# A change to a kernel

A Trainium2 kernel in Tile for eight cores. Each change is traced through the code before it is run; then its result is given, and at the end why.

## The inputs

From the reference program:

~~~python
D_MODEL = 1024
BATCH = 1
SEQ = 512
DEPTH = 1
CHUNK = 64
CONV_WIDTH = 31
CONV_DIM = D_MODEL
RWKV_DIM = D_MODEL
RWKV_HEAD = 64
RWKV_HEADS = RWKV_DIM // RWKV_HEAD
DECAY_LORA = 64
AAA_LORA = 64
GATE_LORA = 128
D_FF = 4 * D_MODEL
N_BRANCH = 2
RMS_EPS = 1e-6
LN_EPS = 1e-5
GN_EPS = 64e-5
RWKV_COLS = 3 * RWKV_DIM + DECAY_LORA + AAA_LORA + GATE_LORA
IN_COLS = 2 * CONV_DIM + RWKV_COLS + N_BRANCH * D_MODEL
kernel_name = 'hybrid_conformer_rwkv7_adaln_block'
_first_inputs = setup_float32
_narrow_inputs = setup_float32
~~~

The reference program's inputs, by name, type and shape, before any split over the cores:

~~~text
x: bfloat16 [1, 512, 1024]
c: bfloat16 [1, 1024]
w_ada: bfloat16 [1, 1024, 6144]
b_ada: bfloat16 [1, 6144]
g_norm1: bfloat16 [1, 1024]
w_in: bfloat16 [1, 1024, 7424]
conv_w: bfloat16 [1, 31, 1024]
conv_b: bfloat16 [1, 1024]
conv_ln_g: bfloat16 [1, 1024]
conv_ln_b: bfloat16 [1, 1024]
w_conv_pw: bfloat16 [1, 1024, 1024]
b_conv_pw: bfloat16 [1, 1024]
rwkv_mix: bfloat16 [1, 3328]
rwkv_w0: bfloat16 [1, 1024]
rwkv_w2: bfloat16 [1, 64, 1024]
rwkv_a0: bfloat16 [1, 1024]
rwkv_a2: bfloat16 [1, 64, 1024]
rwkv_g2: bfloat16 [1, 128, 1024]
rwkv_k_k: bfloat16 [1, 1024]
rwkv_k_a: bfloat16 [1, 1024]
rwkv_r_k: bfloat16 [1, 16, 64]
rwkv_gn_g: bfloat16 [1, 1024]
rwkv_gn_b: bfloat16 [1, 1024]
w_rwkv_o: bfloat16 [1, 1024, 1024]
w_out: bfloat16 [1, 1024, 1024]
g_norm2: bfloat16 [1, 1024]
w_ff1: bfloat16 [1, 1024, 4096]
w_ff2: bfloat16 [1, 4096, 1024]
g_final: bfloat16 [1024]
~~~

## The kernel

This version passes the check below. Parts that the changes do not touch are left out, as marked.

~~~python
import contextlib
import math
import numpy as np
import ml_dtypes
from concourse import mybir
import concourse.bass as bass
from concourse.libnrt import PhysicalAddress, get_dma_mask_from_physical, logical_to_physical_core_id
BF = mybir.dt.bfloat16
F32 = mybir.dt.float32
ACT = mybir.ActivationFunctionType
ALU = mybir.AluOpType
GROUPS = [list(range(8))]
A_DEC = math.exp(-0.5)
def input_shard_spec():
    ax = ("core_a", "core_b", "hbm")
    return {
        "conv_w": (None, None, ax),
        "conv_b": (None, ax),
        "rwkv_w0": (None, ax),
        "rwkv_w2": (None, None, ax),
        "rwkv_a0": (None, ax),
        "rwkv_a2": (None, None, ax),
# ... lines 23 to 69 left out
def kernel(tc, ins, outs):
    E = mybir.EngineType
    with tc.sbuf_pool(name="sb", bufs=1) as sb, tc.psum_pool(name="ps", bufs=1) as psp:
        stages = _body(tc, ins, outs, sb, psp)
        full, base = {E.PE, E.SP, E.Activation, E.DVE}, {E.PE, E.SP}
        anchors = []
# ... lines 76 to 82 left out
def _body(tc, ins, outs, sb, psp):
    from concourse.kernels.custom_comms import mesh
    nc = tc.nc
    ins = {k: v[:] for k, v in ins.items()}
# ... lines 87 to 89 left out
    V, S, G, PE, SP = nc.vector, nc.scalar, nc.gpsimd, nc.tensor, nc.sync
    SYNC = mybir.DependencyInfo(mybir.DependencyClass.Sync, mybir.DependencyReason.DATA)
    I32 = mybir.dt.int32
    cnt = [0]
    def T(shape, dt=BF, name=None, tag=None, bufs=None):
        if tag is None:
            return sb.tile(shape, dt, name=name)
        return sb.tile(shape, dt, name=name, tag=tag, bufs=bufs or 1)
    def P(tag, shape, dt=F32, bufs=None):
        cnt[0] += 1
        return psp.tile(shape, dt, tag=tag, name=f"{tag}{cnt[0]}", bufs=bufs)
    def PA(shape, dt=F32):
        return P("A", shape, dt, bufs=3)
    def PB(shape, dt=F32):
        return P("B", shape, dt, bufs=5)
    def gate(dma, after):
        tc.add_manual_dep(dma.ins, after.ins.name, SYNC, reason="gate")
        return dma
    RK = 0.375 ** 0.5
    def rsq(va, y, t):
        for _ in rsq_steps(va, y, t):
            pass
    def rsq_steps(va, y, t, yo=None):
        V.tensor_scalar(y.bitcast(I32), va.bitcast(I32), -0.5, 1594420397.0, ALU.mult, ALU.add)
        yield
        V.tensor_tensor(t, y, y, ALU.mult)
        yield
        V.tensor_tensor(t, t, va, ALU.mult)
        yield
        V.scalar_tensor_tensor(t, t, -2.0431732493, t, ALU.add, ALU.mult)
        yield
        V.scalar_tensor_tensor(y if yo is None else yo, t, 1.8761839244, y, ALU.add, ALU.mult)
        yield
    x_t = T([128, 4, 1024], BF, "x_t", "s_x")
    def ldx(eng, a):
        eng.dma_start(out=x_t[:, a, :], in_=ins["x"][0][a * 128:(a + 1) * 128, :])
    crow = T([8, 128], BF, "crow")
    idt = T([128, 128], BF, "idt")
    K = T([128, carr.shape[1]], BF, "K")
# ... lines 129 to 147 left out
    def C(name, n=None):
        o, w = off[name]
        v = K[:, o:o + w]
        if n is not None:
            v = v.unsqueeze(1).to_broadcast([128, n, w])
        return v
    ones = T([128, 512], BF, "ones")
# ... lines 155 to 166 left out
    G.dma_start(out=R2[0:48, :], in_=ins["b_ada"][0].rearrange("(r f) -> r f", f=128))
    G.dma_start(out=R2[48:56, :], in_=ins["g_norm1"][0].rearrange("(r f) -> r f", f=128))
# ... lines 169 to 171 left out
        G.dma_start(out=R1[5 + i:6 + i, :], in_=ins[nm])
    G.dma_start(out=w0r[0:1, :], in_=ins["rwkv_w0"])
    G.dma_start(out=R1[8:9, :], in_=ins["rwkv_r_k"].rearrange("a h j -> a (h j)"))
    G.dma_start(out=R1[9:10, :], in_=ins["rwkv_gn_g"])
    G.dma_start(out=R1[10:11, :], in_=ins["rwkv_gn_b"])
    G.dma_start(out=R1[11:12, :], in_=ins["conv_b"])
# ... lines 178 to 180 left out
    def sq_act(a):
        S.activation(sqd[:, 0, :], x_t[:, a, :], ACT.Square, accum_out=ss1[:, a:a + 1])
    sq_act(0)
    sq_act(3)
    V.scalar_tensor_tensor(sqd[:, 1, :], x_t[:, 1, :], 1.0, x_t[:, 1, :], ALU.mult, ALU.mult, accum_out=ss1[:, 1:2])
    pc = PA([128, 8], BF)
    PE.transpose(pc[:], crow[:], idt[0:8, 0:8])
    ccol = T([128, 8], F32, "ccol")
# ... lines 189 to 198 left out
    S.dma_start(out=Rc[0:15, :].rearrange("j (two c) -> j two c", two=2), in_=cw[0:30, 0:64].rearrange("(j two) c -> j two c", two=2))
    S.dma_start(out=Rc[15:16, 0:64], in_=cw[30:31, 0:64])
    S.dma_start(out=Rc[16:31, 64:128], in_=cw[0:30, 64:128].rearrange("(j two) c -> j two c", two=2)[:, 0, :])
    S.dma_start(out=Rc[16:31, 0:64], in_=cw[0:30, 64:128].rearrange("(j two) c -> j two c", two=2)[:, 1, :])
    S.dma_start(out=Rc[31:32, 64:128], in_=cw[30:31, 64:128])
# ... lines 204 to 208 left out
    def warm(n):
        pw = PB([128, 512])
        for _ in range(n):
            PE.matmul(pw[:], lhsT=ones[:, 0:128], rhs=ones[:], start=True, stop=True)
    warm(7)
    pm = PA([128, 2])
    for q in range(2):
        for k in range(8):
# ... lines 217 to 220 left out
    mesh.tile_mesh_allgather_device(tc, mg1[:], mod1[:], "R p f -> S p R f", replica_groups=GROUPS)
    p2 = PA([128, 56], BF)
    PE.transpose(p2[:], R2[0:56, :], idt[0:56, 0:56])
    warm(2)
# ... lines 225 to 227 left out
    def load_w(name, off_c):
        g_, i_ = wslot[name]
        t = wgrp[g_][:, i_]
        src = ins["w_in"][0][:, bass.ds(pidS * 128 + off_c, 128)]
        wt[name] = t
        return SP.dma_start(out=t, in_=src.rearrange("(k p) c -> p k c", p=128))
# ... lines 234 to 239 left out
    V.tensor_copy(col2[:, 0:56], p2[:])
    pho = [PA([128, 4, 64]) for _ in range(2)]
    for k in range(8):
        PE.matmul(pho[k // 4][:, k % 4, :], lhsT=xo[:, k * 128:(k + 1) * 128], rhs=dgo[:], start=True, stop=True)
    pxs = {}
    def trx(k):
        pxs[k] = PB([128, 512])
        for a in range(4):
            PE.matmul(pxs[k][:, a * 128:(a + 1) * 128], lhsT=x_t[:, a, k * 128:(k + 1) * 128], rhs=dgr[:, a, :], start=True, stop=True)
    trx(0)
    p1 = PA([128, 12], BF)
    PE.transpose(p1[:], R1[:], idt[0:12, 0:12])
    for k in range(1, 5):
# ... lines 253 to 260 left out
    def mod_evac(e, dst, src, k):
        if e:
            S.activation(dst, src, ACT.Identity, bias=md[:, k:k + 1], scale=s1[:, k:k + 1])
        else:
            V.tensor_scalar(dst, src, s1[:, k:k + 1], md[:, k:k + 1], ALU.mult, ALU.add)
    for k in range(8):
        mod_evac(k // 4, ho[:, k, :], pho[k // 4][:, k % 4, :], k)
    plo = PA([128, 2, 64])
    for j, nm in enumerate(("wa", "g")):
        for k in range(8):
            PE.matmul(plo[:, j, :], lhsT=wt[nm][:, k, :], rhs=ho[:, k, :], start=k == 0, stop=k == 7)
    hT = T([128, 8, 512], BF, "hT", "s_hT")
    KORD = list(range(8))
    def hev(k):
        mod_evac(k % 2 or k == 6, hT[:, k, :], pxs[k][:], k)
# ... lines 276 to 287 left out
    for k in range(2, 8):
        if k < 5:
            trx(k + 3)
        hev(k)
    pcl = PA([128, 32], BF)
    PE.transpose(pcl[:], Rc[:], idt[0:32, 0:32])
    colc = T([128, 32], F32, "colc")
    S.copy(colc[:], pcl[:])
    i64t = C("i64")
    dg = T([128, 2, 16, 64], BF, "dg", "s_dg")
# ... lines 298 to 305 left out
    omix = {n: pre[:, 5 + i:6 + i] for i, n in enumerate(["r", "k", "v", "wa", "g"])}
    yield [i_ld]
    queue = []
    def fill(n):
        while n > 0 and queue:
            kind, f = queue.pop(0)
            f()
            if kind:
                n -= kind
    def drain():
        while queue and queue[0][0] == 0:
            queue.pop(0)[1]()
    def need(key):
        while key not in st:
            assert queue, key
            kind, f = queue.pop(0)
            f()
    def pmm(p, name, k):
        kk = KORD[k]
        PE.matmul(p[:], lhsT=wt[name][:, kk, :], rhs=hT[:, kk, :], start=k == 0, stop=k == 7)
    def proj(name, alloc=PB):
        p = alloc([128, 512])
        for k in range(8):
            pmm(p, name, k)
        return p
    def sm_a(name, p, u):
        S.activation(u[:], p[:], ACT.Copy, scale=omix[name])
    def sm_b(name, p, u):
        V.scalar_tensor_tensor(u[:, 1:512], p[:, 0:511], mixc[name], u[:, 1:512], ALU.mult, ALU.add)
    def shift_mix(name, p):
        u = T([128, 512], BF, "u_" + name, {"wa": "b10", "g": "b11"}.get(name))
        sm_a(name, p, u)
        sm_b(name, p, u)
        return u
    st = {}
    def q_proj(name):
        def mk(k):
            def f():
                if k == 0:
                    st["p" + name] = PA([128, 512])
                pmm(st["p" + name], name, k)
            return f
        for k in range(8):
            queue.append((1, mk(k)))
    def q_op(f):
        queue.append((0, f))
# ... lines 352 to 354 left out
    def o_sma(nm, u):
        def f():
            sm_a(nm, st["p" + nm], u)
            st["u_" + nm] = 1
        return f
    def o_tz():
        S.activation(tz[:], st["pzb"][:], ACT.Tanh, scale=0.5)
# ... lines 362 to 364 left out
    q_op(o_tz)
    q_proj("za")
    p_k = proj("k")
    u_wa = T([128, 512], BF, "u_wa", "b10")
    wa_raw = lall[:, 0].rearrange("p r f -> p (r f)")
    g_raw = lall[:, 1].rearrange("p r f -> p (r f)")
    i_ua = V.tensor_scalar(u_wa[:], wa_raw, omix["wa"], None, ALU.mult)
    V.scalar_tensor_tensor(u_wa[:, 1:512], wa_raw[:, 0:511], mixc["wa"], u_wa[:, 1:512], ALU.mult, ALU.add)
    for i in range(2):
        for j in range(16):
            gate(G.tensor_scalar(dg[:, i, j, :], i64t, colc[:, 16 * i + j:16 * i + j + 1], 1.0, ALU.mult, ALU.mult), i_ua)
    tw = T([64, 512], BF, "tw", "b0")
    S.activation(tw[:], u_wa[0:64, :], ACT.Tanh)
    pa_ = PB([128, 512])
    PE.matmul(pa_[:], lhsT=w2a2[64:128, :], rhs=u_wa[64:128, :], start=True, stop=True)
    pw_ = PB([128, 4, 128])
    PE.matmul(pw_[:], lhsT=ones[0:64, 0:128], rhs=w0r[:].unsqueeze(1).to_broadcast([64, 4, 128]), start=True, stop=False)
    for b in range(4):
        PE.matmul(pw_[:, b, :], lhsT=tw[:, b * 128:(b + 1) * 128], rhs=w2a2[0:64, :], start=False, stop=b == 3)
    u_k = shift_mix("k", p_k)
    thw = T([128, 4, 128], F32, "thw", "f0")
    S.activation(thw[:], pw_[:], ACT.Tanh, scale=0.5)
    tha = T([128, 512], BF, "tha", "b8")
    S.activation(tha[:], pa_[:], ACT.Tanh, bias=ha0, scale=0.5)
    sig = T([128, 4, 128], BF, "sig", "b6")
    kneg = T([128, 512], BF, "kneg", "b3")
    V.tensor_scalar(kneg[:], u_k[:], nkk, None, ALU.mult)
    V.tensor_scalar(sig[:], thw[:], 0.5, 0.5, ALU.mult, ALU.add)
    ksq = T([128, 512], BF, "ksq", "b5")
    S.activation(ksq[:], u_k[:], ACT.Square, scale=nkk)
    nas = T([128, 512], BF, "nas", "b1")
    V.tensor_scalar(nas[:], tha[:], -0.5, -0.5, ALU.mult, ALU.add)
    ab = T([128, 512], BF, "ab", "b2")
    V.tensor_tensor(ab[:], kneg[:], nas[:], ALU.mult)
    fill(6)
    pcc = [PB([128, 4, 65]) for _ in range(2)]
    for i in range(2):
        for j in range(2):
            PE.matmul(pcc[i][:, 2 * j:2 * j + 2, :].rearrange("p a b -> p (a b)"), lhsT=sig[:, 2 * i + j, :], rhs=C("cum"), start=True, stop=True)
    pss = PB([128, 4, 2])
    for b in range(4):
        PE.matmul(pss[:, b, :], lhsT=ksq[:, b * 128:(b + 1) * 128], rhs=C("sel"), start=True, stop=True)
    Ep = T([128, 8, 65], BF, "Ep")
    Em = T([128, 8, 64], BF, "Em")
    nh_ = [slice(0, 4), slice(4, 8)]
    for i in range(2):
        S.activation(Ep[:, nh_[i], :], pcc[i][:], ACT.Exp, scale=-A_DEC)
        S.activation(Em[:, nh_[i], :], pcc[i][:, :, 1:65], ACT.Exp, scale=A_DEC)
    def tok_bcast(p, src, blocks):
        for b in blocks:
            for h in range(2):
                PE.matmul(p[h * 64:h * 64 + 64, (b - blocks[0]) * 128:(b - blocks[0] + 1) * 128], lhsT=src[:, b, h:h + 1].to_broadcast([128, 64]), rhs=ident, start=True, stop=True)
    rr = T([128, 4, 2], F32, "rr")
    rrb = T([128, 4, 2], BF, "rrb")
    V.tensor_scalar(rr[:], pss[:], 1e-24, None, ALU.max)
    AR = T([128, 8, 2, 64], BF, "AR")
    def c3(t_):
        return t_[:].rearrange("p (n t) -> p n t", t=64)
    V.reciprocal(rr[:], rr[:])
    V.tensor_copy(rrb[:], rr[:])
    fill(3)
    prr = PB([128, 512])
    tok_bcast(prr, rrb, range(4))
    bh = T([128, 512], BF, "bh")
    for q in nh_:
        V.tensor_tensor(AR[:, q, 0, :], c3(kneg)[:, q], Ep[:, q, 0:64], ALU.mult)
        V.tensor_tensor(c3(ab)[:, q], c3(ab)[:, q], Em[:, q], ALU.mult)
    for q in nh_:
        V.tensor_tensor(c3(bh)[:, q], c3(prr)[:, q], c3(ab)[:, q], ALU.mult)
    sm_a("r", st["pr"], u_r)
    dd = T([128, 8], F32, "dd")
    V.memset(dd[:, 7:8], 1.0)
    V.tensor_copy(dd[:, 3:4], pcc[0][:, 3, 64:65])
    V.tensor_copy(dd[:, 0:3], pcc[0][:, 0:3, 64])
    V.tensor_copy(dd[:, 4:7], pcc[1][:, 0:3, 64])
    V.tensor_tensor(dd[:, 3:4], dd[:, 3:4], pcc[1][:, 0, 0:1], ALU.subtract)
    V.tensor_tensor(dd[:, 0:3], dd[:, 0:3], pcc[0][:, 1:4, 0], ALU.subtract)
    V.tensor_tensor(dd[:, 4:7], dd[:, 4:7], pcc[1][:, 1:4, 0], ALU.subtract)
    S.activation(dd[:, 0:7], dd[:, 0:7], ACT.Exp, scale=-A_DEC)
    fill(3)
    big = {}
    R3 = T([40, 128], BF, "R3")
    for i, nm in enumerate(["g_norm2", "conv_ln_g", "conv_ln_b", "b_conv_pw"]):
        SP.dma_start(out=R3[8 * i:8 + 8 * i, :], in_=ins[nm][0].rearrange("(r f) -> r f", f=128))
    SP.dma_start(out=R3[32:40, :], in_=ins["g_final"].rearrange("(r f) -> r f", f=128))
    hist = [i_ld]
    def paced(dma):
        if len(hist) >= 3:
            gate(dma, hist[-3])
        hist.append(dma)
    Gm = T([128, 8, 2, 64], BF, "Gm")
    G.memset(Gm[0:64, :, 1, :], 0.0)
    G.memset(Gm[64:128, :, 0, :], 0.0)
    def load_big(nm):
        t = T([128, 8, 1024], BF, nm, "s_pw" if nm == "w_conv_pw" else None)
        for q_ in range(4):
            paced(SP.dma_start(out=t[:, q_ * 2:q_ * 2 + 2, :], in_=ins[nm][0][q_ * 256:(q_ + 1) * 256, :].rearrange("(k p) c -> p k c", p=128)))
        big[nm] = t
    load_big("w_conv_pw")
    ada2 = T([128, 8, 512], BF, "ada2", "s_ada2")
    for q_ in range(2):
        paced(SP.dma_start(out=ada2[:, q_ * 4:q_ * 4 + 4, :], in_=ins["w_ada"][0][q_ * 512:(q_ + 1) * 512, bass.ds(pidS * 512 + 2048, 512)].rearrange("(k p) c -> p k c", p=128)))
    load_big("w_rwkv_o")
    load_big("w_out")
    def blk(n):
        return n // 2, (n % 2) * 64
    RA = [PB([128, 4, 64]) for h in range(2)]
    Lp = [PB([128, 4, 64]) for h in range(2)]
    HS = [slice(0, 64), slice(64, 128)]
    def hn(f):
        for n in range(8):
            b, o = blk(n)
            for h in range(2):
                f(h, n, b, o, HS[h])
    hn(lambda h, n, b, o, hs: PE.matmul(RA[h][o:o + 64, b, :], lhsT=bh[hs, n * 64:n * 64 + 64], rhs=AR[hs, n, 0, :], start=True, stop=True))
    hn(lambda h, n, b, o, hs: PE.matmul(Lp[h][o:o + 64, b, :], lhsT=AR[hs, n, 0, :], rhs=bh[hs, n * 64:n * 64 + 64], start=True, stop=True))
    DT, D, Lr, ET32, ET64, Z, X = [], [], [], [], [], [], []
    for h in range(2):
        for lst, nm, src, mk in ((DT, "DT", RA, "mDT"), (D, "D", Lp, "mD")):
            t = T([128, 4, 64], BF, f"{nm}{h}")
            i_D = V.tensor_tensor(t[:], src[h][:], C(mk, 4), ALU.mult)
            lst.append(t)
        t = T([128, 4, 64], BF, f"Lr{h}")
        i_Lr = S.copy(t[:], RA[h][:])
        Lr.append(t)
    fill(3)
    yield [i_Lr, i_D]
    for nm, lst in (("mE32T", ET32), ("mE64T", ET64)):
        for h in range(2):
            t = T([128, 4, 64], BF, f"{nm}{h}")
            G.tensor_tensor(t[:], Lr[h][:], C(nm, 4), ALU.mult)
            lst.append(t)
    def smm(dst, l, r, eye=None, add=None):
        for b in range(4):
            for o in (0, 64):
                if add is not None:
                    PE.matmul(dst[o:o + 64, b, :], lhsT=i64t[o:o + 64, :], rhs=add[o:o + 64, b, :], start=True, stop=False)
                    PE.matmul(dst[o:o + 64, b, :], lhsT=l[o:o + 64, b, :], rhs=r[o:o + 64, b, :], start=False, stop=True)
                    continue
                if eye is not None:
                    PE.matmul(dst[o:o + 64, b, :], lhsT=eye[o:o + 64, b, :], rhs=i64t[o:o + 64, :], start=True, stop=False)
                PE.matmul(dst[o:o + 64, b, :], lhsT=l[o:o + 64, b, :], rhs=r[o:o + 64, b, :], start=eye is None, stop=True)
    def evac(e, dst, src):
        return V.tensor_copy(dst, src) if e == 0 else S.copy(dst, src)
    step = [0]
    def hop(copies, adds, between=None, bal=False, split=False):
        step[0] += 1
        res, pend = [], []
        for h in range(2):
            cs, as_ = copies(h), adds(h)
            pc_ = pa2 = None
            if cs:
                pc_ = PB([128, len(cs), 4, 64])
                for j, (l, r, e) in enumerate(cs):
                    smm(pc_[:, j], l, r, e)
            if as_:
                pa2 = PB([128, len(as_), 4, 64])
                for j, (l, r, z) in enumerate(as_):
                    smm(pa2[:, j], l, r, add=z if split and h else None)
            out_ = []
            if cs:
                t = T([128, len(cs), 4, 64], BF, f"ic{step[0]}_{h}", f"ic{h}", 3)
                evac(h if bal else 1, t[:], pc_[:])
                out_ += [t[:, j] for j in range(len(cs))]
            if as_:
                t = T([128, len(as_), 4, 64], BF, f"ia{step[0]}_{h}", f"ia{h}", 3)
                if split and h:
                    S.copy(t[:], pa2[:])
                for j, (l, r, z) in enumerate(as_):
                    if not (split and h):
                        V.tensor_tensor(t[:, j], pa2[:, j], z[:], ALU.add)
                out_ += [t[:, j] for j in range(len(as_))]
            res.append(out_)
        if between:
            between()
        return res
    AV = T([128, 4, 2, 128], BF, "AV")
    bT = T([128, 4, 128], BF, "bT")
    kT = T([128, 4, 128], BF, "kT")
    vT = T([128, 4, 128], BF, "vT")
    kf = T([128, 512], BF, "kf", "b4")
    kp_ = T([128, 512], BF, "kp_")
    kh = T([128, 512], BF, "kh")
    KM, LMr = [None, None], [None, None]
    def aux_AV():
        pt = PB([128, 4, 128], BF)
        for n in range(8):
            b, o = blk(n)
            PE.transpose(pt[o:o + 64, b, :], AR[:, n, 0, :], ident)
        S.copy(AV[:, :, :, 0:64], pt[:].rearrange("p b (h j) -> p b h j", h=2))
    def aux_T(dst, src):
        pt = PB([128, 4, 128], BF)
        for b in range(4):
            PE.transpose(pt[:, b, :], src[:, b * 128:(b + 1) * 128], ident)
        S.copy(dst[:], pt[:])
    def aux_vT():
        pt = PB([128, 4, 128])
        for b in range(4):
            PE.matmul(pt[:, b, :], lhsT=u_v[:, b * 128:(b + 1) * 128], rhs=C("cen"), start=True, stop=True)
        S.copy(vT[:], pt[:])
    def aux_KM():
        ts = [PB([128, 4, 128]) for h in range(2)]
        hn(lambda h, n, b, o, hs: PE.matmul(ts[h][o:o + 64, b, :], lhsT=kh[hs, n * 64:n * 64 + 64], rhs=AR[hs, n, :, :], start=True, stop=True))
        mk = K[:, off["su"][0]:off["su"][0] + 128].unsqueeze(1).to_broadcast([128, 4, 128])
        for h in range(2):
            KM[h] = T([128, 4, 128], BF, f"KM{h}")
        V.tensor_tensor(KM[0][:], ts[0][:], mk, ALU.mult)
        S.copy(KM[1][:], ts[1][:])
        for c0, c1 in ((0, 64), (64, 128)):
            G.tensor_tensor(KM[1][:, :, c0:c1], KM[1][:, :, c0:c1], mk[:, :, c0:c1], ALU.mult)
    def aux_LM():
        ts = [PB([128, 4, 64]) for h in range(2)]
        hn(lambda h, n, b, o, hs: PE.matmul(ts[h][o:o + 64, b, :], lhsT=bh[hs, n * 64:n * 64 + 64], rhs=AR[hs, n, 1, :], start=True, stop=True))
        for h in range(2):
            LMr[h] = T([128, 4, 64], BF, f"LM{h}")
            V.tensor_tensor(LMr[h][:], ts[h][:], C("incl", 4), ALU.mult)
    def aux_pl():
        pl = PB([128, 4, 2, 64])
        for h in range(2):
            for n in range(8):
                b, o = blk(n)
                PE.matmul(pl[o:o + 64, b, h, :], lhsT=KM[h][o:o + 64, b, 0:64], rhs=vT[o:o + 64, b, h * 64:h * 64 + 64], start=True, stop=True)
        V.tensor_copy(AV[:, 0:2, :, 64:128], pl[:, 0:2])
        S.copy(AV[:, 2:4, :, 64:128], pl[:, 2:4])
    Zp = [T([128, 544], BF, f"zp{i}") for i in range(2)]
    for i in range(2):
# ... lines 591 to 595 left out
    snz = exb[:, 0].rearrange("p (a b) -> p a b", a=8)
    rcz = exb[:, 1].rearrange("p (a b) -> p a b", a=8)
    sng = exb[:, 2:4].rearrange("p x (a g b) -> p (x a) g b", g=2, b=64)
    rcg = exb[:, 4:6].rearrange("p x (a g b) -> p (x a) g b", g=2, b=64)
    def o_zc0():
        V.tensor_scalar(tz[:], tz[:], 0.5, 0.5, ALU.mult, ALU.add)
        V.tensor_tensor(Zp[0][0:64, 30:542], st["pza"][0:64, :], tz[0:64, :], ALU.mult)
    def o_zc1():
        V.tensor_tensor(Zp[1][64:128, 30:542], st["pza"][64:128, :], tz[64:128, :], ALU.mult)
    def o_zs():
        V.tensor_copy(Zp[0][64:128, 0:542], Zp[0][0:64, 1:543])
        S.copy(Zp[1][0:64, 0:542], Zp[1][64:128, 1:543])
    def q_conv(j0, j1):
        def mk(j):
            def f():
                if j == 0:
                    st["pcv"] = PA([128, 512])
                for i in range(2):
                    PE.matmul(st["pcv"][i * 64:i * 64 + 64, :], lhsT=dg[:, i, j, :], rhs=Zp[i][:, 2 * j:2 * j + 512], start=j == 0, stop=j == 15)
            return f
        for j in range(j0, j1):
            queue.append((1, mk(j)))
    def o_cv():
        st["snz"] = S.activation(snz, st["pcv"][:].rearrange("p (d t) -> p d t", t=64), ACT.Identity, bias=c_cb)
        mesh.tile_mesh_alltoall_device(tc, rcz, snz, replica_groups=GROUPS, stream="z")
        st["z"] = 1
    tts = {}
    def o_gate(i, nm):
        def f():
            tt = T([128, 512], BF, "t_" + nm)
            S.activation(tt[:], st["p" + nm][:], ACT.Tanh, scale=0.5)
            tts[nm] = tt
        return f
    def o_gate2(i, nm):
        def f():
            V.tensor_scalar(sng[:, :, i, :], tts[nm][:].rearrange("p (d t) -> p d t", t=64), 0.5, 0.5, ALU.mult, ALU.add)
            if i == 1:
                mesh.tile_mesh_alltoall_device(tc, rcg.rearrange("p r a t -> p r (a t)"), sng.rearrange("p r a t -> p r (a t)"), replica_groups=GROUPS, stream="g")
        return f
    u_g = T([128, 512], BF, "u_g", "b11")
    tg = T([128, 512], BF, "tg", "b9")
    G1 = T([128, 512], BF, "G1")
    B2 = T([128, 512], BF, "B2")
    gg = T([128, 512], BF, "gg")
    rk = T([128, 512], BF, "rk")
    bon = T([128, 512], BF, "bon")
    brk = T([128, 128], BF, "brk")
    def o_g1():
        G.tensor_scalar(u_g[:], g_raw, omix["g"], None, ALU.mult)
        V.scalar_tensor_tensor(u_g[:, 1:512], g_raw[:, 0:511], mixc["g"], u_g[:, 1:512], ALU.mult, ALU.add)
    def o_g2():
        S.activation(tg[:], u_g[:], ACT.Tanh, scale=0.5)
        G.tensor_scalar(tg[:], tg[:], 0.5, 0.5, ALU.mult, ALU.add)
    def o_g3():
        st["pgg"] = PA([128, 512])
        PE.matmul(st["pgg"][:], lhsT=g2[:], rhs=tg[:], start=True, stop=True)
        G.tensor_tensor(rk[:], u_r[:], kp_[:], ALU.mult)
        G.tensor_scalar(brk[:], C("bo"), rkc, None, ALU.mult)
    def o_g4():
        S.copy(gg[:], st["pgg"][:])
        st["pbn"] = PA([128, 512])
        PE.matmul(st["pbn"][:], lhsT=brk[:], rhs=rk[:], start=True, stop=True)
        S.activation(G1[:], st["pgg"][:], ACT.Copy, scale=gng)
        st["G1"] = 1
    def o_g5():
        S.copy(bon[:], st["pbn"][:])
        G.tensor_tensor(bon[:], bon[:], u_v[:], ALU.mult)
    def o_g6():
        S.activation(bon[:], bon[:], ACT.Identity, bias=gnb)
        G.tensor_tensor(B2[:], bon[:], gg[:], ALU.mult)
        st["B2"] = 1
    mod2 = T([128, 4], F32, "mod2")
    mg2 = T([128, 8, 4], F32, "mg2")
    def mod2_mm(q0, q1):
        pm2 = PB([128, q1 - q0])
        for q_ in range(q0, q1):
            for k in range(8):
                PE.matmul(pm2[:, q_ - q0:q_ - q0 + 1], lhsT=ada2[:, k, q_ * 128:(q_ + 1) * 128], rhs=sc[:, k:k + 1], start=k == 0, stop=k == 7)
        S.copy(mod2[:, q0:q1], pm2[:])
        if q1 == 4:
            mesh.tile_mesh_allgather_device(tc, mg2[:], mod2[:], "R p f -> S p R f", replica_groups=GROUPS, stream="m")
    colb = T([128, 24], BF, "colb")
    def o_p3():
        p3 = PA([128, 40], BF)
        PE.transpose(p3[:], R3[:], idt[0:40, 0:40])
        S.copy(col2[:, 56:96], p3[:])
        S.copy(colb[:], p3[:, 8:32])
    xT = T([128, 8, 64], BF, "xT", "b1")
    def o_xT():
        pxo = PA([128, 8, 64], BF)
        for k in range(8):
            PE.transpose(pxo[:, k, :], xo[:, k * 128:(k + 1) * 128], idt[0:64, 0:64])
        S.copy(xT[:], pxo[:])
    q_proj("v")
    q_op(o_sma("v", u_v))
    q_op(o_p3)
    q_conv(0, 1)
    q_op(o_g3)
    q_conv(1, 3)
    q_op(o_g4)
    q_conv(3, 5)
    q_op(o_g5)
    q_conv(5, 16)
    q_op(o_cv)
    q_proj("gc")
    q_op(o_gate(0, "gc"))
    q_proj("gr")
    q_op(o_gate(1, "gr"))
    def btw(n, *fs):
        def f():
            fill(n)
            for g_ in fs:
                g_()
        return f
    def zadd():
        for h in range(2):
            t = T([128, 4, 64], BF, f"Z1{h}")
            V.tensor_tensor(t[:], DT[h][:], C("i64", 4), ALU.add)
            Z.append(t)
    def u_rb():
        sm_b("r", st["pr"], u_r)
    D2 = hop(lambda h: [(DT[h], D[h], None), (D[h], DT[h], None)], lambda h: [], btw(3, zadd, u_rb), bal=True)
    q = hop(lambda h: [(D2[h][1], D2[h][0], None), (D2[h][0], D2[h][1], None)], lambda h: [(D2[h][0], Z[h], Z[h])], btw(3, aux_AV))
    V.tensor_tensor(AR[:, :, 1, :], c3(u_r), Ep[:, :, 1:65], ALU.mult)
    V.tensor_scalar(kf[:], tha[:], hka, ika, ALU.mult, ALU.add)
    V.tensor_tensor(kp_[:], u_k[:], kf[:], ALU.mult)
    q2 = hop(lambda h: [(q[h][1], q[h][0], None)], lambda h: [(q[h][0], q[h][2], q[h][2])], btw(3, lambda: aux_T(bT, bh)))
    V.tensor_tensor(c3(kh), c3(kp_), Em[:], ALU.mult)
    o_zc0()
    q3 = hop(lambda h: [(q2[h][1], q2[h][0], q2[h][1])], lambda h: [(q2[h][0], q2[h][1], q2[h][1])], btw(3, lambda: aux_T(kT, kh)))
    o_zc1()
    o_zs()
    f32_ = hop(lambda h: [(ET32[h], q3[h][0], None)], lambda h: [], btw(3, o_g1, aux_KM), bal=True)
    q4 = hop(lambda h: [], lambda h: [(q3[h][1], f32_[h][0], q3[h][0]), (f32_[h][0], q3[h][1], q3[h][1])], lambda: (o_g2(), fill(3)), split=True)
    f64_ = hop(lambda h: [(ET64[h], q4[h][0], None)], lambda h: [], btw(2), bal=True)
    need("u_v")
    sm_b("v", st["pv"], u_v)
    zf = hop(lambda h: [], lambda h: [(f64_[h][0], q4[h][1], q4[h][1])], btw(0, aux_vT, lambda: fill(2), aux_pl, lambda: fill(1), aux_LM, lambda: fill(1)), split=True)
    ZF = [zf[h][0] for h in range(2)]
    WU = []
    pwu = []
    for h in range(2):
        t = PB([128, 4, 128])
        for n in range(8):
            b, o = blk(n)
            PE.matmul(t[o:o + 64, b, :], lhsT=ZF[h][o:o + 64, b, :], rhs=AV[o:o + 64, b, h, :], start=True, stop=True)
        w = T([128, 4, 128], BF, f"WU{h}")
        i_s = evac(h, w[:], t[:])
        WU.append(w)
    fill(2)
    drain()
    Hs = T([128, 8, 64], F32, "Hs")
    Q = T([128, 8, 64], BF, "Q")
    Y1 = T([128, 8, 64], F32, "Y1")
    def pairs(f):
        for b in range(4):
            for par in range(2):
                for h in range(2):
                    f(par, slice(par * 64, par * 64 + 64), b, h, HS[h])
    tg_, th_ = [None, None], [None, None]
    for lst, par in ((tg_, 1), (th_, 0), (th_, 1), (tg_, 0)):
        lst[par] = PB([128, 4, 64])
    def gmm(par, os, b, h, hh):
        PE.matmul(tg_[par][hh, b, :], lhsT=WU[h][os, b, 0:64], rhs=bT[os, b, hh], start=True, stop=False)
        PE.matmul(tg_[par][hh, b, :], lhsT=i64t[os, :], rhs=i64t[os, :], start=False, stop=True)
    def hmm(par, os, b, h, hh):
        PE.matmul(th_[par][hh, b, :], lhsT=bT[os, b, hh], rhs=WU[h][os, b, 64:128], start=True, stop=False)
        PE.matmul(th_[par][hh, b, :], lhsT=kT[os, b, hh], rhs=vT[os, b, hh], start=False, stop=True)
    pairs(gmm)
    pairs(hmm)
    for par in (1, 0):
        for h in range(2):
            i_s = S.copy(Gm[HS[h], par::2, h, :], tg_[par][HS[h]])
    def hs_ev(par):
        return V.tensor_tensor(Hs[:, par::2, :], th_[par][:], dd[:, par::2].unsqueeze(2).to_broadcast([128, 4, 64]), ALU.mult)
    hs_ev(0)
    St = T([128, 8, 64], BF, "St")
    G.memset(St[:, 0, :], 0.0)
    i_v = V.tensor_copy(St[:, 1, :], Hs[:, 0, :])
    y2s = T([128, 8, 64], BF, "y2s", "b12")
    y2r = T([128, 8, 64], BF, "y2r", "b0")
    y2 = y2s[:].rearrange("p n t -> p (n t)")
    d_ = T([128, 512], BF, "d_")
    dgm = T([128, 512], BF, "dgm")
    dsq = T([128, 512], BF, "dsq", "b13")
    gv = T([128, 4, 2], F32, "gv")
    gy = T([128, 4, 2], F32, "gy")
    gt = T([128, 4, 2], F32, "gt")
    gb = T([128, 4, 2], BF, "gb")
    Y1f = Y1[:].rearrange("p n t -> p (n t)")
    def gn_a(n0, n1, pv, b0):
        cs = slice(n0 * 64, n1 * 64)
        w = (n1 - n0) * 64
        pY = PB([128, w])
        for n in range(n0, n1):
            for h in range(2):
                hh = slice(h * 64, h * 64 + 64)
                PE.matmul(pY[hh, (n - n0) * 64:(n - n0) * 64 + 64], lhsT=St[hh, n, :], rhs=Q[hh, n, :], start=True, stop=True)
        V.tensor_tensor(d_[:, cs], pY[:], Y1f[:, cs], ALU.add)
        S.activation(dsq[:, cs], d_[:, cs], ACT.Square)
        def fin_():
            for b in range(n0 // 2, n1 // 2):
                PE.matmul(pv[:, b - b0, :], lhsT=dsq[:, b * 128:(b + 1) * 128], rhs=C("sel64"), start=True, stop=True)
        return fin_
    def gn_b(b0, b1, pv):
        s_ = slice(b0, b1)
        V.tensor_scalar(gv[:, s_], pv[:], RK, RK * 64e-5, ALU.mult, ALU.add)
        yield
        yield from rsq_steps(gv[:, s_], gy[:, s_], gt[:, s_])
        V.tensor_copy(gb[:, s_], gy[:, s_])
    def gn_m(n0, n1):
        need("G1")
        cs = slice(n0 * 64, n1 * 64)
        V.tensor_tensor(dgm[:, cs], d_[:, cs], G1[:, cs], ALU.mult)
    def tokproj(w, act, o0, o1):
        p = PA([128, o1 - o0, 64])
        for o in range(o0, o1):
            for k in range(8):
                PE.matmul(p[:, o - o0, :], lhsT=w[:, k, o * 128:(o + 1) * 128], rhs=act[:, k, :], start=k == 0, stop=k == 7)
        return p
    gps = {}
    def gn_bc(n0, n1):
        gps[n0] = PB([128, (n1 - n0) * 64])
        tok_bcast(gps[n0], gb, range(n0 // 2, n1 // 2))
    def gn_mul(n0, n1):
        cs = slice(n0 * 64, n1 * 64)
        V.tensor_tensor(dgm[:, cs], gps[n0][:], dgm[:, cs], ALU.mult)
    def gn_add(n0, n1):
        need("B2")
        cs = slice(n0 * 64, n1 * 64)
        return V.tensor_tensor(y2[:, cs], dgm[:, cs], B2[:, cs], ALU.add)
    def bc8(col, n=8):
        return col.unsqueeze(2).to_broadcast([128, n, 64])
    def bct(row, n=8):
        return row.unsqueeze(1).to_broadcast([128, n, 64])
    mu = T([128, 64], F32, "mu")
    dz = T([128, 8, 64], BF, "dz")
    dzs = T([128, 8, 64], BF, "dzs", "b14")
    zs = T([128, 8, 64], BF, "zs", "b10")
    def ln_a():
        need("z")
        pmn = PA([128, 64])
        for k in range(8):
            PE.matmul(pmn[:], lhsT=ones[:, 0:128], rhs=rcz[:, k, :], start=k == 0, stop=k == 7)
        st["mu"] = V.tensor_scalar(mu[:], pmn[:], 1.0 / 1024, None, ALU.mult)
        G.tensor_tensor(dz[:, 4:8], rcz[:, 4:8], bct(mu[:], 4), ALU.subtract)
    def ln_d():
        V.tensor_tensor(dz[:, 0:4], rcz[:, 0:4], bct(mu[:], 4), ALU.subtract)
        S.activation(dzs[:, 0:4], dz[:, 0:4], ACT.Square)
        S.activation(dzs[:, 4:8], dz[:, 4:8], ACT.Square)
        G.tensor_tensor(hzb[:, 0], dz[:], bc8(colb[:, 0:8]), ALU.mult)
    va = T([128, 64], F32, "va")
    yr = T([128, 64], F32, "yr")
    yrb = T([128, 64], BF, "yrb")
    tn = T([128, 64], F32, "tn")
    hzb = T([128, 3, 8, 64], BF, "hzb", "s_lora")
    def ln_b1():
        pvr = PB([128, 64])
        for k in range(8):
            PE.matmul(pvr[:], lhsT=ones[:, 0:128], rhs=dzs[:, k, :], start=k == 0, stop=k == 7)
        st["pvr"] = pvr
    def ln_b2():
        V.tensor_scalar(va[:], st["pvr"][:], RK / 1024, RK * 1e-5, ALU.mult, ALU.add)
        yield
        yield from rsq_steps(va[:], yr[:], tn[:], yrb[:])
        xn, hz, tz2 = hzb[:, 0], hzb[:, 1], hzb[:, 2]
        hq = [slice(0, 4), slice(4, 8)]
        def ma(q):
            V.tensor_tensor(hz[:, q], xn[:, q], bct(yrb[:], 4), ALU.mult)
            if q.start == 0:
                yield
            V.tensor_tensor(hz[:, q], hz[:, q], bc8(colb[:, q.start + 8:q.stop + 8], 4), ALU.add)
            S.activation(tz2[:, q], hz[:, q], ACT.Tanh, scale=0.5)
        for q in hq:
            yield from ma(q)
        for q in hq:
            i_z = V.scalar_tensor_tensor(zs[:, q], tz2[:, q], 1.0, hz[:, q], ALU.add, ALU.mult)
        yield i_z
    tq = [PA([128, 4, 64]) for par in range(2)]
    def qmm(par, os, b, h, hh):
        PE.matmul(tq[par][hh, b, :], lhsT=WU[h][os, b, 0:64], rhs=LMr[h][os, b, :], start=True, stop=True)
    pairs(qmm)
    yield [i_v, i_s]
    hs_ev(1)
    ty = [PB([128, 4, 64]) for par in range(2)]
    def ymm(par, os, b, h, hh):
        PE.matmul(ty[par][hh, b, :], lhsT=WU[h][os, b, 64:128], rhs=LMr[h][os, b, :], start=True, stop=False)
        PE.matmul(ty[par][hh, b, :], lhsT=vT[os, b, hh], rhs=KM[h][os, b, 64:128], start=False, stop=True)
    pairs(ymm)
    cht = PB([128, 8, 64])
    def chain(n):
        PE.matmul(cht[:, n, :], lhsT=Gm[:, n].rearrange("p h j -> p (h j)"), rhs=St[:, n, :], start=True, stop=True)
        return V.scalar_tensor_tensor(St[:, n + 1, :], cht[:, n, :], dd[:, n:n + 1], Hs[:, n, :], ALU.mult, ALU.add)
    def q_ev(par):
        V.tensor_tensor(Q[:, par::2, :], tq[par][:], AR[:, par::2, 1, :], ALU.add)
    chain(1)
    q_ev(0)
    for par in range(2):
        S.copy(Y1[:, par::2, :], ty[par][:])
    o_g6()
    fill(2)
    chain(2)
    q_ev(1)
    fill(2)
    chain(3)
    need("z")
    chain(4)
    pv0 = PB([128, 2, 2])
    f0 = gn_a(0, 4, pv0, 0)
    fill(1)
    chain(5)
    fill(2)
    gn_m(0, 4)
    chain(6)
    mod2_mm(0, 1)
    f0()
    fill(1)
    g0 = gn_b(0, 2, pv0)
    for _ in range(4):
        next(g0)
    pv1 = PB([128, 2, 2])
    f1 = gn_a(4, 8, pv1, 2)
    next(g0)
    o_xT()
    fill(1)
    ln_a()
    fill(1)
    f1()
    for _ in g0:
        pass
    fill(1)
    gn_bc(0, 4)
    g1 = gn_b(2, 4, pv1)
    next(g1)
    gn_m(4, 8)
    next(g1)
    next(g1)
    ln_d()
    next(g1)
    gn_mul(0, 4)
    next(g1)
    fill(4)
    ln_b1()
    lb = ln_b2()
    gn_add(0, 4)
    for _ in g1:
        pass
    mod2_mm(1, 2)
    gn_bc(4, 8)
    fill(2)
    next(lb)
    gn_mul(4, 8)
    next(lb)
    i_y2 = gn_add(4, 8)
    mesh.tile_mesh_alltoall_device(tc, y2r[:], y2s[:], replica_groups=GROUPS, stream="y")
    next(lb)
    next(lb)
    fill(100)
    mod2_mm(2, 4)
    o_gate2(0, "gc")()
    next(lb)
    next(lb)
    next(lb)
    o_gate2(1, "gr")()
    po = [tokproj(big["w_rwkv_o"], y2r, 4 * hf, 4 * hf + 4) for hf in range(2)]
    yc = T([128, 8, 64], BF, "yc")
    mt = T([128, 8, 64], BF, "mt", "b3")
    for i_zs in lb:
        pass
    for hf in range(2):
        os_ = slice(4 * hf, 4 * hf + 4)
        G.tensor_tensor(yc[:, os_], rcg[:, os_, 0, :], bc8(colb[:, 16 + 4 * hf:20 + 4 * hf], 4), ALU.mult)
        i_mt = V.tensor_tensor(mt[:, os_], po[hf][:], rcg[:, os_, 1, :], ALU.mult)
    G.tensor_tensor(md[:, 16:48], mg2[:].rearrange("p a b -> p (a b)"), col2[:, 16:48], ALU.add)
    gate1 = md[:, 16:24]
    s2 = T([128, 8], F32, "s2")
    G.tensor_scalar(s2[:], md[:, 32:40], 1.0, None, ALU.add)
    G.tensor_tensor(s2[:], s2[:], col2[:, 56:64], ALU.mult)
    g1s = T([128, 8], F32, "g1s")
    G.tensor_tensor(g1s[:], gate1, s2[:], ALU.mult)
    xTs = T([128, 8, 64], F32, "xTs", "f1")
    sh2b = T([128, 8], BF, "sh2b")
    G.tensor_copy(sh2b[:], md[:, 24:32])
    gate2b = T([128, 8], BF, "gate2b")
    G.tensor_copy(gate2b[:], md[:, 40:48])
    gfinb = T([128, 8], BF, "gfinb")
    G.tensor_copy(gfinb[:], col2[:, 88:96])
    yield [i_mt]
    mrg = T([128, 8, 64], BF, "mrg", "b8")
    mu_ = T([128, 8, 64], BF, "mu_")
    ppw = [tokproj(big["w_conv_pw"], zs, 4 * hf, 4 * hf + 4) for hf in range(2)]
    half = [slice(0, 4), slice(4, 8)]
    def o_mu(hf):
        V.scalar_tensor_tensor(mu_[:, half[hf]], ppw[hf][:], 0.5, rcg[:, half[hf], 0, :], ALU.mult, ALU.mult)
    def o_add(dst, a_, b_, hf):
        V.tensor_tensor(dst[:, half[hf]], a_[:, half[hf]], b_[:, half[hf]], ALU.add)
# ... lines 992 to 1007 left out
    HP = [(0, 2), (2, 4), (4, 8)]
# ... lines 1009 to 1013 left out
    def out_mm(o0, o1, kh_):
        for o in range(o0, o1):
            for k in range(4 * kh_, 4 * kh_ + 4):
                i, j, e = oslot[o]
                PE.matmul(pout[i][:, j, :], lhsT=big["w_out"][:, k, o * 128:(o + 1) * 128], rhs=mrg[:, k, :], start=j == 0 and k == 0, stop=e and k == 7, skip_group_check=True)
# ... lines 1019 to 1029 left out
    for hf in range(2):
        os_ = slice(4 * hf, 4 * hf + 4)
        S.activation(sq2[:, os_], x1[:, os_], ACT.Square)
    g2bc = T([128, 256], BF, "g2bc")
    gfbc = T([128, 256], BF, "gfbc")
    for srcc, dst in ((gate2b, g2bc), (gfinb, gfbc)):
        pb_ = PA([128, 2, 128])
        for j in range(2):
            for q in range(4):
                k = 2 * q + j
                PE.matmul(pb_[q * 32:q * 32 + 32, j, :], lhsT=srcc[:, k:k + 1].to_broadcast([128, 32]), rhs=ident, start=True, stop=True, tile_position=(0, q * 32))
        S.copy(dst[:], pb_[:].rearrange("p a b -> p (a b)"))
    pfb = PA([128, 4])
    for f in range(4):
        for k in range(8):
# ... lines 1045 to 1055 left out
    for i, (k0, k1) in enumerate(HP):
        for f in range(4):
            for k in range(k0, k1):
                i_mm = PE.matmul(pf4[f][:], lhsT=ff1[:, k, f * 128:(f + 1) * 128], rhs=hall[i][:, :, k - k0, :], start=k == 0, stop=k == 7)
            if i == 1 and f == 0:
                ps2 = PA([128, 64])
                for k in range(8):
                    PE.matmul(ps2[:], lhsT=ones[:, 0:128], rhs=sq2[:, k, :], start=k == 0, stop=k == 7)
                x1b = T([128, 8, 64], BF, "x1b", "b6")
                S.copy(x1b[:], x1[:])
                v2 = T([128, 64], F32, "v2")
                r2 = T([128, 64], F32, "r2")
# ... lines 1068 to 1084 left out
    PIECES = [(0, 256), (256, 128), (384, 128)]
# ... lines 1086 to 1088 left out
    sq3 = T([128, 512], BF, "sq3", "b5")
    def pv_(t_, c0, w):
        return t_[:, 8 * c0:8 * (c0 + w)].rearrange("p (d c) -> p d c", d=8)
    def ff2_mm(p, c0, w, d, f):
        t0, c = d * 64 + c0 // 256 * 32, c0 % 256
        for q in range(4):
            PE.matmul(p[q * 32:q * 32 + 32, :], lhsT=hid[:, f, t0:t0 + 32], rhs=ff2[:, f, q * 256 + c:q * 256 + c + w], start=f == 0, stop=f == 3, tile_position=(0, q * 32))
    of = T([128, 2, 256], BF, "of", "b6")
# ... lines 1097 to 1106 left out
    def reduce_piece(pi, gfp):
        c0, w = PIECES[pi]
        h, c = c0 // 256, c0 % 256
        p = PA([128, w])
        PE.matmul(p[:], lhsT=C("perm"), rhs=x1t[:, c0:c0 + w], start=True, stop=False)
        for r in range(8):
            PE.matmul(p[:], lhsT=C("perm"), rhs=pv_(fr, c0, w)[:, r, :], start=False, stop=r == 7)
        i_sq = S.activation(sq3[:, c0:c0 + w], p[:], ACT.Square, accum_out=ss3[:, pi:pi + 1])
        V.tensor_tensor(of[:, h, c:c + w], p[:], gfp[:, c:c + w], ALU.mult)
        return i_sq
    fsb = fs[:, 2048:4096].rearrange("p (j d c) -> p j d c", j=2, d=8)
    g2v = g2bc[:].rearrange("p (j c) -> p j c", j=2)
    def a2a(pi):
        c0, w = PIECES[pi]
        mesh.tile_mesh_alltoall_device(tc, pv_(fr, c0, w), pv_(fs, c0, w), replica_groups=GROUPS, stream=f"f{pi}")
    def ff2_half(h):
        d, c0, w = 0, h * 256, 256
        if h == 0:
            ps4 = [(PA if i < 3 else PB)([128, w]) for i in range(6)]
            for f in range(4):
                for d in range(6):
# ... lines 1128 to 1141 left out
    def norm(h, pis):
        pf = PB([128, 1])
        for pi in pis:
            PE.matmul(pf[:], lhsT=hsf[:], rhs=ss3[:, pi:pi + 1], start=pi == pis[0], stop=pi == pis[-1])
        return V.tensor_scalar(v3[h][:], pf[:], 1 / 1024, 1e-6, ALU.mult, ALU.add)
# ... lines 1147 to 1150 left out
    gfp = T([128, 256], BF, "gfp", "b2p")
    S.copy(gfp[:], pgf[:])
    reduce_piece(0, gfp)
    norm(0, [0])
    reduce_piece(1, gfp)
    i_sq = reduce_piece(2, gfp)
    yield [i_sq, norm(1, [1, 2])]
    with tc.collective(replica_groups=GROUPS, shared_outs=[fin[:, 0], fin[:, 1], r3a[0][:], r3a[1][:]], sems=2, stream="gather") as tcc:
        for arm in tc.SwitchCoreId([mybir.EngineType.Pool], n=128):
# ... lines 1160 to 1186 left out
~~~

## The check

Each version is built for the chip and then run in the instruction-level simulator with its race detector on. The run must end, and the outputs must be finite and agree with the reference within bounds. A version can fail by a data race, a semaphore race, a deadlock, NaN or inf, wrong values, a read of memory that it has not written, or a refusal by the build. The simulator fills memory that was never written with NaN and refuses most reads of bytes that still belong to an earlier tile. Tile gives a tile its slot at its first write; tiles of one tag take their slots in the order in which the code first writes them, while other ready work may be reordered; a deadlock over slots is found when the kernel is built.

## Change 1, to the kernel above

~~~diff
--- before.py
+++ after.py
@@ -452,9 +452,10 @@
         if len(hist) >= 3:
             gate(dma, hist[-3])
         hist.append(dma)
-    Gm = T([128, 8, 2, 64], BF, "Gm")
-    G.memset(Gm[0:64, :, 1, :], 0.0)
-    G.memset(Gm[64:128, :, 0, :], 0.0)
+    Gm = [T([128, 4, 2, 64], BF, f"Gm{par}") for par in range(2)]
+    for par in range(2):
+        G.memset(Gm[par][0:64, :, 1, :], 0.0)
+        G.memset(Gm[par][64:128, :, 0, :], 0.0)
     def load_big(nm):
         t = T([128, 8, 1024], BF, nm, "s_pw" if nm == "w_conv_pw" else None)
         for q_ in range(4):
@@ -689,9 +690,9 @@
     q_proj("v")
     q_op(o_sma("v", u_v))
     q_op(o_p3)
-    q_conv(0, 1)
+    q_conv(0, 2)
     q_op(o_g3)
-    q_conv(1, 3)
+    q_conv(2, 3)
     q_op(o_g4)
     q_conv(3, 5)
     q_op(o_g5)
@@ -727,7 +728,7 @@
     o_zs()
     f32_ = hop(lambda h: [(ET32[h], q3[h][0], None)], lambda h: [], btw(3, o_g1, aux_KM), bal=True)
     q4 = hop(lambda h: [], lambda h: [(q3[h][1], f32_[h][0], q3[h][0]), (f32_[h][0], q3[h][1], q3[h][1])], lambda: (o_g2(), fill(3)), split=True)
-    f64_ = hop(lambda h: [(ET64[h], q4[h][0], None)], lambda h: [], btw(2), bal=True)
+    f64_ = hop(lambda h: [(ET64[h], q4[h][0], None)], lambda h: [], btw(1), bal=True)
     need("u_v")
     sm_b("v", st["pv"], u_v)
     zf = hop(lambda h: [], lambda h: [(f64_[h][0], q4[h][1], q4[h][1])], btw(0, aux_vT, lambda: fill(2), aux_pl, lambda: fill(1), aux_LM, lambda: fill(1)), split=True)
@@ -752,9 +753,8 @@
             for par in range(2):
                 for h in range(2):
                     f(par, slice(par * 64, par * 64 + 64), b, h, HS[h])
-    tg_, th_ = [None, None], [None, None]
-    for lst, par in ((tg_, 1), (th_, 0), (th_, 1), (tg_, 0)):
-        lst[par] = PB([128, 4, 64])
+    tgt, tht = PB([128, 2, 4, 64]), PB([128, 2, 4, 64])
+    tg_, th_ = [[t_[:, par] for par in range(2)] for t_ in (tgt, tht)]
     def gmm(par, os, b, h, hh):
         PE.matmul(tg_[par][hh, b, :], lhsT=WU[h][os, b, 0:64], rhs=bT[os, b, hh], start=True, stop=False)
         PE.matmul(tg_[par][hh, b, :], lhsT=i64t[os, :], rhs=i64t[os, :], start=False, stop=True)
@@ -765,13 +765,13 @@
     pairs(hmm)
     for par in (1, 0):
         for h in range(2):
-            i_s = S.copy(Gm[HS[h], par::2, h, :], tg_[par][HS[h]])
+            i_s = S.copy(Gm[par][HS[h], :, h, :], tg_[par][HS[h]])
     def hs_ev(par):
-        return V.tensor_tensor(Hs[:, par::2, :], th_[par][:], dd[:, par::2].unsqueeze(2).to_broadcast([128, 4, 64]), ALU.mult)
-    hs_ev(0)
+        return V.tensor_tensor(Hs[:, par::2, :], th_[par], dd[:, par::2].unsqueeze(2).to_broadcast([128, 4, 64]), ALU.mult)
     St = T([128, 8, 64], BF, "St")
     G.memset(St[:, 0, :], 0.0)
-    i_v = V.tensor_copy(St[:, 1, :], Hs[:, 0, :])
+    i_v = V.tensor_scalar(St[:, 1, :], th_[0][:, 0, :], dd[:, 0:1], None, ALU.mult)
+    hs_ev(0)
     y2s = T([128, 8, 64], BF, "y2s", "b12")
     y2r = T([128, 8, 64], BF, "y2r", "b0")
     y2 = y2s[:].rearrange("p n t -> p (n t)")
@@ -801,8 +801,7 @@
         s_ = slice(b0, b1)
         V.tensor_scalar(gv[:, s_], pv[:], RK, RK * 64e-5, ALU.mult, ALU.add)
         yield
-        yield from rsq_steps(gv[:, s_], gy[:, s_], gt[:, s_])
-        V.tensor_copy(gb[:, s_], gy[:, s_])
+        yield from rsq_steps(gv[:, s_], gy[:, s_], gt[:, s_], gb[:, s_])
     def gn_m(n0, n1):
         need("G1")
         cs = slice(n0 * 64, n1 * 64)
@@ -838,11 +837,10 @@
         for k in range(8):
             PE.matmul(pmn[:], lhsT=ones[:, 0:128], rhs=rcz[:, k, :], start=k == 0, stop=k == 7)
         st["mu"] = V.tensor_scalar(mu[:], pmn[:], 1.0 / 1024, None, ALU.mult)
-        G.tensor_tensor(dz[:, 4:8], rcz[:, 4:8], bct(mu[:], 4), ALU.subtract)
+        for q in (slice(0, 4), slice(4, 8)):
+            G.tensor_tensor(dz[:, q], rcz[:, q], bct(mu[:], 4), ALU.subtract)
+            S.activation(dzs[:, q], dz[:, q], ACT.Square)
     def ln_d():
-        V.tensor_tensor(dz[:, 0:4], rcz[:, 0:4], bct(mu[:], 4), ALU.subtract)
-        S.activation(dzs[:, 0:4], dz[:, 0:4], ACT.Square)
-        S.activation(dzs[:, 4:8], dz[:, 4:8], ACT.Square)
         G.tensor_tensor(hzb[:, 0], dz[:], bc8(colb[:, 0:8]), ALU.mult)
     va = T([128, 64], F32, "va")
     yr = T([128, 64], F32, "yr")
@@ -871,27 +869,29 @@
         for q in hq:
             i_z = V.scalar_tensor_tensor(zs[:, q], tz2[:, q], 1.0, hz[:, q], ALU.add, ALU.mult)
         yield i_z
-    tq = [PA([128, 4, 64]) for par in range(2)]
+    tqt = PB([128, 2, 4, 64])
+    tq = [tqt[:, par] for par in range(2)]
     def qmm(par, os, b, h, hh):
         PE.matmul(tq[par][hh, b, :], lhsT=WU[h][os, b, 0:64], rhs=LMr[h][os, b, :], start=True, stop=True)
     pairs(qmm)
     yield [i_v, i_s]
     hs_ev(1)
-    ty = [PB([128, 4, 64]) for par in range(2)]
+    tyt = PB([128, 2, 4, 64])
+    ty = [tyt[:, par] for par in range(2)]
     def ymm(par, os, b, h, hh):
         PE.matmul(ty[par][hh, b, :], lhsT=WU[h][os, b, 64:128], rhs=LMr[h][os, b, :], start=True, stop=False)
         PE.matmul(ty[par][hh, b, :], lhsT=vT[os, b, hh], rhs=KM[h][os, b, 64:128], start=False, stop=True)
     pairs(ymm)
     cht = PB([128, 8, 64])
     def chain(n):
-        PE.matmul(cht[:, n, :], lhsT=Gm[:, n].rearrange("p h j -> p (h j)"), rhs=St[:, n, :], start=True, stop=True)
+        PE.matmul(cht[:, n, :], lhsT=Gm[n % 2][:, n // 2].rearrange("p h j -> p (h j)"), rhs=St[:, n, :], start=True, stop=True)
         return V.scalar_tensor_tensor(St[:, n + 1, :], cht[:, n, :], dd[:, n:n + 1], Hs[:, n, :], ALU.mult, ALU.add)
     def q_ev(par):
-        V.tensor_tensor(Q[:, par::2, :], tq[par][:], AR[:, par::2, 1, :], ALU.add)
+        V.tensor_tensor(Q[:, par::2, :], tq[par], AR[:, par::2, 1, :], ALU.add)
     chain(1)
     q_ev(0)
     for par in range(2):
-        S.copy(Y1[:, par::2, :], ty[par][:])
+        S.copy(Y1[:, par::2, :], ty[par])
     o_g6()
     fill(2)
     chain(2)
~~~

### Trace

**Step 1. The hunks in order.**
- `Gm` becomes two tiles of [128, 4, 2, 64], one per parity, each with its own two memsets.
- One conv item moves ahead of `o_g3` in the queue, and `btw(2)` at `f64_` becomes `btw(1)`.
- `tg_` and `th_`, formerly four "B" tiles, become views of `tgt` and `tht`, each [128, 2, 4, 64] fp32.
- The copies into `Gm` are reindexed. `St[:, 1, :]` comes straight from `th_[0]` and `dd`, and `hs_ev(0)` moves after it.
- `gn_b` lets `rsq_steps` write `gb` itself, and the final copy goes.
- `ln_a` computes all of `dz` on GpSimd and also the squares; `ln_d` keeps only the product.
- `tq` (two "A" tiles) and `ty` (two "B" tiles) become views of the "B" tiles `tqt` and `tyt`. `chain` indexes the split `Gm`.

**Step 2. Gm.** `Gm[n % 2][:, n // 2]` must be the old `Gm[:, n]`. The old write `par::2` put b at n = 2b + par.
- n = 1 gives tile 1, row 0; n = 4 gives tile 0, row 2; n = 6 gives tile 0, row 3. All agree.
- The zero halves are `[0:64, :, 1, :]` and `[64:128, :, 0, :]` of both tiles. The copies fill `Gm[par][HS[h], :, h, :]`, so every byte read by `chain` has a writer.
- GpSimd touches only SBUF here. This hunk closes.

**Step 3. The queue.** Could a conv matmul be issued before `Zp` is filled, or `o_g6` before `o_g5`?
- `o_zs()` stands before the `f32_` hop. The queue head as of the earlier hops is partly left out, but `o_zc0` reads `st["pza"]`, so `za` has been started by then.
- If `za` is exhausted at that point, `v` takes eight items over three `fill(3)` calls, and conv 0 is the ninth, inside `q4`.
- `f64_` then issues conv 1. `fill(2)` issues `o_g3`, conv 2, `o_g4`, conv 3. The next `fill(1)` issues conv 4, and the last one `o_g5` and conv 5.
- `o_g5` therefore precedes the direct `o_g6()`. `o_g3` still follows `o_g2`, which `q4` runs before its fill. `need("G1")` and `need("z")` pull whatever is left. No fault appears.

**Step 4. gn_b.** Does the generator still stop at the same places? It yields once after `gv` and five times in `rsq_steps`, as before.
- For `g0`, four `next` calls and a fifth cover `gv` and four steps; the loop then runs the last step, which writes `gb[:, s_]`.
- `gn_bc(0, 4)` follows that loop. For `g1`, five `next` calls are likewise followed by the loop and then `gn_bc(4, 8)`.
- `gy` loses its refined value, but no other printed reader uses it. The bf16 output is an SBUF write on VectorE. Closed.

**Step 5. ln_a, ln_d.** `dz[:, q]` is written from `rcz` after `need("z")` and from `mu`, written one line earlier by VectorE. `dzs` reads each half after its write and is complete in program order before `ln_b1`. All GpSimd operands are in SBUF. `hzb[:, 0]` still follows `dz`. Closed.

**Step 6. St and Hs.** `St[:, 1, :]` used to be `Hs[:, 0, :]`, which is `th_[0][:, 0, :]` times `dd[:, 0]`. The new scalar multiply gives the same value with an fp32 [128, 1] scalar. It reads one PSUM tensor, which VectorE allows. `hs_ev(0)` precedes the chain's use of `Hs[:, 2, :]`. Closed.

**Step 7. Slots.** Tag "B" has five slots. `tgt`, `tht`, `tqt`, `tyt` and `cht` are five tiles, each 2 × 4 × 64 × 4 = 2048 bytes, or 8 × 64 × 4 = 2048 for `cht`: one bank each. `tgt` is freed by the `Gm` copies, whose inputs do not depend on a later "B" tile; `tht` by `hs_ev(1)`. `pv0` and `pY` can then get slots. No cycle is seen.

**Step 8. Accumulation bits in the shared bank.** Does `start=True` for par 1 spoil a par 0 group? The zero region is the whole bank over the written quadrants. In `gmm` the start and its accumulate are adjacent on the queue, so each group is finished before another start clears bits. Matmuls run in program order, so the sums themselves would be safe on this count.

**Step 9. Row tiles in the shared bank.** Which part of the array does each matmul use? `gmm` has `lhsT=WU[h][os, b, 0:64]` with `os` = partitions par × 64 to par × 64 + 63.
- The row tile is therefore par × 64, and the output `tg_[par][hh, b, :]` makes the column tile h × 64.
- For b = 0 the trips are: par 0, h 0: tile (0, 0), bank of `tgt`, partitions 0–63, columns 0–63. Then par 0, h 1: tile (0, 64), partitions 64–127. Then par 1, h 0: tile (64, 0), partitions 0–63, columns 256–319 of the same bank.
- A middle trip, b = 2, and the last, b = 3, repeat this pattern.

So tiles (0, 0) and (64, 0) write one bank and the same quadrants from different row tiles, two or three matmuls apart, with no wait between. The Trainium skill's PSUM page states that different row tiles may not access one bank at the same time, and that software must order them. Writes of this kind into one bank × quadrant raise a collision even at distinct columns.

**Step 10. Does anything order them?** Matmuls start and complete in program order, but the Trainium skill's TensorE page shows matmuls on different row groups overlapping, starting about 4 ns apart. Queue order is thus no protection. Tile gives two TensorE instructions queue order only, and the case of different row tiles in one bank is outside its bank tracking; a separate PSUM tile per row tile keeps them apart.

The old code had that: `lst[par] = PB(...)`, `tq` and `ty` each had one tile per par. Elsewhere, `RA[h]`, `Lp[h]` and `ts[h]` have one tile per row tile, and `smm` keeps row tile o with output partitions o, so its quadrants differ.

**Step 11. The other merged tiles.** `hmm` on `tht` uses `bT[os]` and `kT[os]`, `qmm` on `tqt` uses `WU[h][os]`, and `ymm` on `tyt` uses `WU[h][os]` and `vT[os]`. All four repeat the fault; the par 0 and par 1 halves share bank and quadrants.

**Step 12. Weighing.** Indexing, generators, queue, slots and values close. What remains is a PSUM bank conflict between concurrent matmuls of two row tiles, first in `pairs(gmm)` on `tgt`, present on every trip and on every schedule that keeps the matmuls adjacent. The forecast is a refusal by the race detector as a PSUM conflict; the remaining doubt is whether its model tracks row tiles.

Verdict before the run: it fails with a data race (chance of passing: 13 in 100).

### Result

The version failed with a data race.

~~~text
concourse.bass_interp.WorkerRaceCondition: Worker process crashed during simulation: 1 (exit code 1), 2 (exit code 1), 3 (exit code 1), 4 (exit code 1), 5 (exit code 1), 6 (exit code 1), 7 (exit code 1), 8 (exit code 1)
Worker 1 raised bass_rust.PsumBankConflict: PSUM bank conflict (core 0): PE WRITE(B71_1135) and the earlier PE WRITE(B71_1135) both use PSUM bank 5, partitions 0-31, and nothing orders them: the earlier instruction is PE instruction #1096 and engine PE is only synchronized with PE instructions through #1084. PSUM collision: two Tensor Engine matmuls from different row tiles (stationary operands at SBUF partitions 0 and 64, tiling mode 64x64) write the same PSUM bank quadrant (partitions 0-63 and 0-63) without ordering. The PE array runs different row tiles of one tiling mode concurrently; on t [cut]
Prior Instruction I-1138 :  PE Matmult out=[dt.float32@B71_1135_set:[[512, 64], [1, 64]]] in=[dt.bfloat16@K_105_set+1158:[[1222, 64], [1, 64]], dt.bfloat16@K_105_set+1158:[[1222, 64], [1, 64]]] start_tensor_calc=False stop_tensor_calc=True tile_size=(64, 64) tile_position=(0, 0) ldweights=False  layer=timed_kernel
Current Instruction I-1141 :  PE Matmult out=[dt.float32@B71_1135_set+256:[[512, 64], [1, 64]]] in=[dt.bfloat16@bT_588_set+32768:[[512, 64], [1, 64]], dt.bfloat16@WU0_1115_set+32768:[[512, 64], [1, 64]]] start_tensor_calc=True stop_tensor_calc=False tile_size=(64, 64) tile_position=(64, 0) ldweights=False  layer=timed_kernel
Prior Instruction Traceback:
File "kernel.py", line 82, in kernel
anchors = next(stages, None) or []
File "kernel.py", line 764, in _body
pairs(gmm)
File "kernel.py", line 755, in pairs
f(par, slice(par * 64, par * 64 + 64), b, h, HS[h])
File "kernel.py", line 760,
~~~

## Trying a fix

Step 9 found this: B71_1135 is `tgt`, I-1138 the par 0 matmul from tile (0, 0), I-1141 the par 1 one from (64, 0) at offset 256. Without a wait between them, each bank × quadrant here needs one row tile; pairing the halves by `par` supplies that for all four merged tiles (step 11), still with two halves per bank.

~~~diff
--- before.py
+++ after.py
@@ -754,6 +754,6 @@
                 for h in range(2):
                     f(par, slice(par * 64, par * 64 + 64), b, h, HS[h])
-    tgt, tht = PB([128, 2, 4, 64]), PB([128, 2, 4, 64])
-    tg_, th_ = [[t_[:, par] for par in range(2)] for t_ in (tgt, tht)]
+    tgh = [PB([128, 2, 4, 64]) for par in range(2)]
+    tg_, th_ = [[t_[:, i] for t_ in tgh] for i in range(2)]
     def gmm(par, os, b, h, hh):
         PE.matmul(tg_[par][hh, b, :], lhsT=WU[h][os, b, 0:64], rhs=bT[os, b, hh], start=True, stop=False)
@@ -870,6 +870,6 @@
             i_z = V.scalar_tensor_tensor(zs[:, q], tz2[:, q], 1.0, hz[:, q], ALU.add, ALU.mult)
         yield i_z
-    tqt = PB([128, 2, 4, 64])
-    tq = [tqt[:, par] for par in range(2)]
+    tqy = [PB([128, 2, 4, 64]) for par in range(2)]
+    tq = [t_[:, 0] for t_ in tqy]
     def qmm(par, os, b, h, hh):
         PE.matmul(tq[par][hh, b, :], lhsT=WU[h][os, b, 0:64], rhs=LMr[h][os, b, :], start=True, stop=True)
@@ -877,6 +877,5 @@
     yield [i_v, i_s]
     hs_ev(1)
-    tyt = PB([128, 2, 4, 64])
-    ty = [tyt[:, par] for par in range(2)]
+    ty = [t_[:, 1] for t_ in tqy]
     def ymm(par, os, b, h, hh):
         PE.matmul(ty[par][hh, b, :], lhsT=WU[h][os, b, 64:128], rhs=LMr[h][os, b, :], start=True, stop=False)
~~~

Row tiles 0 and 64 now write separate banks in all four products. Five "B" tiles including `cht` still suffice, and every release precedes `pY`. ScalarE and VectorE now read halves of one bank, but Tile serializes engines within a tensor, as with `pl`. Each `gmm` group closes before `hmm` clears bits. The remaining risk is a later fault in the moved `ln_a` work or the queue, which the stopped run never reached. Chance of passing: 85 in 100.

The patched version passed the check.

The run confirms the cure: with each bank tied to one parity, and so to one row tile, the patched version passed; it was not run on a chip. The `Gm` copies no longer overlap VectorE's reads of that parity, and `q_ev` waits for `ymm`. "the queue, which the stopped run never reached" is too wide: `btw(1)` and the fills of `zf` stand before `pairs(gmm)`. "every release precedes `pY`" does not hold for `cht`, which `chain(5)` and `chain(6)` still use after the first `pY`; the other four tiles have their last reads before it, and that leaves slots for `pv0` and `pY`. No hunk was tested alone.

## Why change 1 failed

Deciding rule, from the message and the Trainium skill's PSUM page: different row tiles of one tiling mode may not write one bank × quadrant unordered. Before the change, `lst[par] = PB([128, 4, 64])` gave each parity its own tile, hence its own bank.

The hazard is real on the chip when two such writes overlap: that page measured error 1004 at four or more fp32 columns, and here there are 64. This kernel was not run on one.

The trace in hindsight. The forecast was right. Step 9 decided it, and step 10 found nothing ordering the writes. The result settles step 12's doubt whether the checker tracks row tiles.

Step 3's counts are conditional on left-out queue lines. Step 11's conflicts in `tht`, `tqt` and `tyt` were never reported, since the simulation stopped at `tgt`; the patched version has none of them, its tiles being split by parity.

To carry over. When PSUM tiles are merged to save banks, list for each matmul the start partition of its stationary operand: different row tiles of one tiling mode writing the same bank and quadrant need separate tiles, or a wait or an explicit drain that orders them, because queue order alone does not keep them apart.
